# A change to a kernel

A Trainium2 kernel in Tile for eight cores. Each change is traced through the code before it is run; then its result is given, and at the end why.

## The inputs

From the reference program:

~~~python
D_MODEL = 2048
BATCH = 1
SEQ = 512
DEPTH = 1
CHUNK = 64
Q_BLOCK = 128
HEAD_DIM = 128
N_HEADS_TOTAL = D_MODEL // HEAD_DIM
N_MEM_HEADS = 4
N_FOX_HEADS = (N_HEADS_TOTAL - N_MEM_HEADS) // 2
N_GDN_HEADS = N_HEADS_TOTAL - N_MEM_HEADS - N_FOX_HEADS
FOX_W = N_FOX_HEADS * HEAD_DIM
GDN_W = N_GDN_HEADS * HEAD_DIM
MEM_W = N_MEM_HEADS * HEAD_DIM
MIX_W = FOX_W + GDN_W + MEM_W
MEM_LEN = 256
CONV_WIDTH = 4
FF_DIM = -(-8 * D_MODEL // (3 * 256)) * 256
NORM_EPS = 1e-6
_SIZES = (FOX_W, FOX_W, FOX_W, N_FOX_HEADS,
          3 * GDN_W, GDN_W, N_GDN_HEADS, N_GDN_HEADS,
          MEM_W)
IN_COLS = sum(_SIZES)
SPLITS = tuple(int(s) for s in np.cumsum(_SIZES)[:-1])
kernel_name = "hymba_fox_gdn_memory_layer"
_drawn_inputs = setup_float32
def setup_float32(seed: int = 0) -> dict:
    key = jax.random.key(0)
    ks = jax.random.split(key, 24)
    nrm = lambda k, shape, s: jax.random.normal(k, shape, jnp.float32) * s
    gain = lambda k, shape: 1.0 + 0.02 * jax.random.normal(k, shape, jnp.float32)
    dt = jnp.exp(jax.random.uniform(ks[9], (DEPTH, N_GDN_HEADS), jnp.float32,
                                    minval=math.log(1e-3), maxval=math.log(1e-1)))
    return {
        "x": nrm(ks[0], (BATCH, SEQ, D_MODEL), 1.0),
        "mem": nrm(ks[1], (BATCH, MEM_LEN, D_MODEL), 1.0),
        "norm_mix": gain(ks[2], (DEPTH, D_MODEL)),
        "w_in": nrm(ks[3], (DEPTH, D_MODEL, IN_COLS), D_MODEL ** -0.5),
        "fox_f_bias": 2.0 + 0.1 * jax.random.normal(ks[4], (DEPTH, N_FOX_HEADS), jnp.float32),
        "fox_q_norm": gain(ks[5], (DEPTH, HEAD_DIM)),
        "fox_k_norm": gain(ks[6], (DEPTH, HEAD_DIM)),
        "gdn_conv": nrm(ks[7], (DEPTH, CONV_WIDTH, 3 * GDN_W), CONV_WIDTH ** -0.5),
        "gdn_a_log": jnp.log(jax.random.uniform(ks[8], (DEPTH, N_GDN_HEADS), jnp.float32, minval=1.0, maxval=16.0)),
        "gdn_dt_bias": dt + jnp.log(-jnp.expm1(-dt)),
        "gdn_out_norm": gain(ks[10], (DEPTH, HEAD_DIM)),
        "mem_norm": gain(ks[11], (DEPTH, D_MODEL)),
        "w_mem_kv": nrm(ks[12], (DEPTH, D_MODEL, 2 * MEM_W), D_MODEL ** -0.5),
        "mem_q_norm": gain(ks[13], (DEPTH, HEAD_DIM)),
        "mem_k_norm": gain(ks[14], (DEPTH, HEAD_DIM)),
        "w_out": nrm(ks[15], (DEPTH, MIX_W, D_MODEL), MIX_W ** -0.5),
        "norm_ffn": gain(ks[16], (DEPTH, D_MODEL)),
        "w_gate_up": nrm(ks[17], (DEPTH, D_MODEL, 2 * FF_DIM), D_MODEL ** -0.5),
        "w_down": nrm(ks[18], (DEPTH, FF_DIM, D_MODEL), FF_DIM ** -0.5),
    }
def setup_float32(seed=0):
    import zlib
    import numpy as np
    out = dict(_drawn_inputs(seed))
    spreads = {}
    factors = {'norm_mix': 3.78,
     'fox_f_bias': 109.816,
     'fox_q_norm': 8.0,
     'fox_k_norm': 8.0,
     'gdn_out_norm': 6.664,
     'mem_norm': 8.0,
     'mem_q_norm': 8.0,
     'mem_k_norm': 8.0,
     'norm_ffn': 11.683}
    for name, (base, spread) in spreads.items():
        noise = np.random.default_rng([zlib.crc32(name.encode()), seed]).standard_normal(out[name].shape)
        drawn = base * np.exp(spread * noise) if base else spread * noise
        out[name] = __import__('jax').numpy.asarray(drawn.astype(out[name].dtype))
    for name, factor in factors.items():
        out[name] = (out[name] * factor).astype(out[name].dtype)
    return out
def setup_inputs():
    return {k: jnp.asarray(v).astype(jnp.bfloat16) for k, v in setup_float32(0).items()}
~~~

## The kernel

This version passes the check below.

~~~python
import ml_dtypes
import numpy as np
from concourse import bass, mybir
F32 = mybir.dt.float32
BF = mybir.dt.bfloat16
ACT = mybir.ActivationFunctionType
ALU = mybir.AluOpType
AX = mybir.AxisListType
ALL = ("core_a", "core_b", "hbm")
GROUPS = [list(range(8))]
P = 128
D = 2048
KO = 16
T = 512
NT = 4
M = 256
FF = 5632
EPS = 1e-6
SCALE = 128.0 ** -0.5
LEVELS = (2, 4, 8, 16, 32, 64)
def input_shard_spec():
    return {
        "w_out": (None, None, ALL),
        "w_down": (None, None, ALL),
    }
def _constants():
    i = np.arange(P)
    j = i[:, None]
    t = i[None, :]
    f32 = np.concatenate([(j <= t), (j > t), np.ones((P, P))], axis=1).astype(np.float32)
    ident = np.eye(P)
    neg = -1e30
    mstrict = np.where(t > j, 0.0, neg)
    mfox = np.where(t <= j, 0.0, neg)
    def off(b):
        same = (j // (2 * b)) == (t // (2 * b))
        return -(same & ((j % (2 * b)) < b) & ((t % (2 * b)) >= b)).astype(np.float64)
    parts = [ident, mstrict, mfox, np.ones((P, P)), off(1), off(1).T] + [off(b) for b in LEVELS]
    return f32, np.concatenate(parts, axis=1).astype(ml_dtypes.bfloat16)
def kernel(tc, ins, outs):
    nc = tc.nc
    out = outs[0]
    pid = nc.partition_id()
    hd = pid % 6
    mh = pid // 2
    par = pid % 2
    x, mem, w_in, w_kv = ins["x"], ins["mem"], ins["w_in"], ins["w_mem_kv"]
    w_gu, w_dn, w_o = ins["w_gate_up"], ins["w_down"], ins["w_out"]
    cf_np, cb_np = _constants()
    cf_d = nc.inline_tensor(cf_np, name="const_f32")
    cb_d = nc.inline_tensor(cb_np, name="const_bf16")
    from contextlib import ExitStack
    es = ExitStack()
    res = es.enter_context(tc.sbuf_pool(name="res", bufs=1))
    def sb(shape, dt, name, pool=None, tag=None):
        return (pool or res).tile(shape, dt, name=name, tag=tag or name)
    idt = sb([P, P], BF, "idt")
    cb = sb([P, cb_np.shape[1] - P], BF, "cb")
    cf = sb([P, cf_np.shape[1]], F32, "cf")
    w_o_sb = sb([P, KO, 256], BF, "w_o_sb")
    x_own = sb([P, NT, 256], BF, "x_own")
    colsA = sb([P, 12], F32, "colsA")
    gmix = sb([P, 16], F32, "gmix")
    colsB = sb([P, 22], F32, "colsB")
    mh_t = sb([P, 2, 5120], BF, "mh_t")
    mix = [sb([P, 512], BF, f"mix{h}") for h in range(2)]
    mixm = sb([P, M], BF, "mixm")
    hT = [sb([P, 2, M], BF, f"hT{h}") for h in range(2)]
    hg = [sb([P, 2, M], BF, f"hg{h}") for h in range(2)]
    ssr = [sb([1, M], F32, f"ssr{h}") for h in range(2)]
    ssall = [sb([8, M], F32, f"ssall{h}") for h in range(2)]
    rbc = sb([P, 2, M], F32, "rbc")
    eps_t = sb([P, 1], F32, "eps_t")
    rot2 = es.enter_context(tc.sbuf_pool(name="rot2", bufs=2))
    ident = idt[:]
    ones_b = cb[:, 2 * P : 3 * P]
    mfox = cb[:, P : 2 * P]
    mstrict = cb[:, 0:P]
    tri = cf[:, 0:P]
    trigt = cf[:, P : 2 * P]
    ones_f = cf[:, 2 * P : 3 * P]
    foxg = mh_t[:, :, 0:2048].rearrange("p h (r f) -> p h r f", r=8)
    gdng = mh_t[:, :, 2048:4096].rearrange("p h (r f) -> p h r f", r=8)
    memg = mh_t[:, :, 4096:5120].rearrange("p h (r f) -> p h r f", r=8)
    hall = mh_t[:, :, 0:4096].rearrange("p h (r c t) -> p h r c t", r=8, c=2)
    hflat = mh_t[:].rearrange("p h f -> p (h f)")
    def negmask(l):
        return cb[:, (5 + l) * P : (6 + l) * P]
    nm1, nm1t = cb[:, 3 * P : 4 * P], cb[:, 4 * P : 5 * P]
    p1 = ExitStack()
    a1 = p1.enter_context(tc.sbuf_pool(name="a1", bufs=1))
    rot = p1.enter_context(tc.sbuf_pool(name="rot", bufs=2))
    def bank(tag, n):
        return es.enter_context(tc.psum_pool(name="ps_" + tag, bufs=n)), tag
    SM, AT, PJ, TA, FR = bank("sm", 2), bank("at", 1), bank("pj", 2), bank("ta", 1), bank("fr", 2)
    def ps(pool, dt=F32):
        return pool[0].tile([P, 512 if dt == F32 else 1024], dt, name=pool[1])
    def flat2(ap):
        return ap.rearrange("p a b -> p (a b)")
    def order(later, earlier):
        tc.add_manual_dep(
            later.ins, earlier.ins.name,
            mybir.DependencyInfo(mybir.DependencyClass.NoSync, mybir.DependencyReason.DATA), reason="issue order",
        )
    def after(later, earlier):
        tc.add_manual_dep(
            later.ins, earlier.ins.name,
            mybir.DependencyInfo(mybir.DependencyClass.Sync, mybir.DependencyReason.DATA), reason="late load",
        )
    ld0 = nc.scalar.add_instruction(
        mybir.InstLoadActFuncSet(name=nc.get_next_instruction_name(), ins=[], outs=[], act_func_set_id=6)
    )
    def act_fn(out_, in_, fn, **kw):
        i = nc.scalar.activation(out_, in_, fn, **kw)
        if fn in (ACT.Ln, ACT.Exp):
            order(i, ld0)
        return i
    w_g3 = [sb([P, KO, P], BF, f"w_g3{s}", a1) for s in range(3)]
    raw = sb([P, 3, T + 3], BF, "raw", a1)
    diag = sb([P, 12, P], BF, "diag", a1)
    xs_t = [sb([P, 2, 384], BF, f"xs{h}", a1) for h in range(2)]
    x_sb = [None, sb([P, 2, D], BF, "x_sb1", a1)]
    memT = sb([P, KO, P], BF, "memT", a1)
    w_nat = sb([P, KO, 146], BF, "w_nat", a1)
    nat_t = [sb([P, 2, 3, P], BF, f"nat{h}", a1) for h in range(2)]
    x_sb[0] = sb([P, 2, D], BF, "x_sb0", a1)
    w_fv = sb([P, KO, P], BF, "w_fv", a1)
    xT = sb([P, KO, T], BF, "xT", a1)
    rowsA = sb([12, P], BF, "rowsA", a1)
    rowsG = sb([16, P], BF, "rowsG", a1)
    rowsB = sb([22, P], BF, "rowsB", a1)
    nc.scalar.dma_start(out=rowsG[:], in_=ins["norm_mix"][0, :].rearrange("(k p) -> k p", p=P))
    nc.scalar.dma_start(out=idt[:], in_=cb_d[:, 0:P])
    for t in range(NT):
        nc.sync.dma_start(out=x_sb[t // 2][:, t % 2, :], in_=x[0, t * P : (t + 1) * P, :])
    gq = 2310
    for s in range(3):
        nc.gpsimd.dma_start(
            out=rowsA[4 * s : 4 * s + 4, :], in_=ins["gdn_conv"][0, :, bass.ds(hd * P + 768 * s, P)]
        )
    hs = sb([P, 4, 6], BF, "hs", a1)
    nc.gpsimd.memset(hs[:], 0.0)
    for k, n in ((0, "fox_f_bias"), (1, "gdn_dt_bias"), (3, "gdn_a_log")):
        nc.gpsimd.dma_start(
            out=hs[:, k], in_=ins[n][0:1, :].partition_broadcast(P).rearrange("p a b -> p (a b)")
        )
    nc.gpsimd.dma_start(out=rowsB[4:20, :], in_=ins["mem_norm"][0, :].rearrange("(k p) -> k p", p=P))
    def wload(tile_ap, src, off, width):
        return nc.sync.dma_start(
            out=tile_ap, in_=src[0, :, bass.ds(off, width)].rearrange("(k p) c -> p k c", p=P)
        )
    for k, n in enumerate(("fox_q_norm", "fox_k_norm", "mem_q_norm", "mem_k_norm")):
        nc.sync.dma_start(out=rowsB[k : k + 1, :], in_=ins[n][0:1, :])
    for s in range(3):
        wload(w_g3[s][:], w_in, hd * P + (gq + 768 * s), P)
    nc.sync.dma_start(out=cf[:], in_=cf_d[:, :])
    for c0, n, src in ((128, 6, 2304), (134, 12, 5382)):
        nc.sync.dma_start(
            out=w_nat[:, :, c0 : c0 + n], in_=w_in[0, :, src : src + n].rearrange("(k p) c -> p k c", p=P)
        )
    wload(w_nat[:, :, 0:128], w_in, hd * P + 4614, P)
    nc.sync.dma_start(out=cb[:], in_=cb_d[:, P:])
    nc.gpsimd.dma_start(
        out=rowsB[20:22, :], in_=ins["norm_ffn"][0, bass.ds(pid * 256, 256)].rearrange("(k p) -> k p", p=P)
    )
    ogain = sb([P, P], BF, "ogain", a1)
    nc.gpsimd.dma_start(
        out=ogain[:], in_=ins["gdn_out_norm"][0:1, :].partition_broadcast(P).rearrange("p a b -> p (a b)")
    )
    w_fq = sb([P, 2, KO, P], BF, "w_fq", a1, tag="x_sb0")
    w_mkv = sb([P, 2, KO, P], BF, "w_mkv", a1, tag="x_sb1")
    mem_sb = sb([P, D], BF, "mem_sb", a1)
    w_mq = sb([P, KO, P], BF, "w_mq", a1)
    nc.sync.dma_start(out=mem_sb[:], in_=mem[0, bass.ds(par * P, P), :])
    wload(w_mkv[:, 0], w_kv, mh * P, P)
    wload(w_mkv[:, 1], w_kv, mh * P + 512, P)
    wload(w_mq[:], w_in, mh * P + 5394, P)
    wload(w_fq[:, 0], w_in, hd * P, P)
    wload(w_fq[:, 1], w_in, hd * P + 768, P)
    wload(w_fv[:], w_in, hd * P + 1536, P)
    nc.sync.dma_start(out=x_own[:], in_=x[0, :, bass.ds(pid * 256, 256)].rearrange("(t p) c -> p t c", p=P))
    nc.sync.dma_start(out=w_o_sb[:], in_=w_o[0].rearrange("(k p) c -> p k c", p=P))
    def load_gu(dst, q, off):
        return nc.sync.dma_start(
            out=dst,
            in_=w_gu[0, 1024 * q : 1024 * q + 1024, bass.ds(pid * 640 + off, 640)].rearrange("(k p) c -> p k c", p=P),
        )
    nc.vector.memset(eps_t[:], EPS)
    junk = sb([P, P], BF, "junk", a1)
    junkf = sb([P, P], BF, "junkf", a1)
    def rstd_of(ss, n, width, inv):
        r = rot.tile([P, width], F32, name=f"rstd{n}")
        act_fn(r[:], ss, ACT.Ln, bias=eps_t[:], scale=inv)
        act_fn(r[:], r[:], ACT.Exp, scale=-0.5)
        return r
    def rms_diag(src, nt, nm, behind=None, behind_a=None):
        ss = sb([P, 2, nt], F32, "ss" + nm, a1)
        sj = sb([P, 2, 1024], BF, "sj" + nm, a1, tag="pT")
        for t in range(nt):
            a = nc.scalar.activation(sj[:, 0], src[:, t, 0:1024], ACT.Square, accum_out=ss[:, 0, t : t + 1])
            i = nc.vector.tensor_tensor_reduce(
                sj[:, 1], src[:, t, 1024:2048], src[:, t, 1024:2048], 1.0, 0.0, ALU.mult, ALU.add,
                ss[:, 1, t : t + 1],
            )
            if behind is not None:
                order(i, behind)
                order(a, behind_a)
        s2 = sb([P, nt], F32, "s2" + nm, a1)
        nc.vector.tensor_tensor(s2[:], ss[:, 0], ss[:, 1], ALU.add)
        r = rstd_of(s2[:], "x", nt, 1.0 / D)
        dg = sb([P, nt, P], BF, "dg" + nm, a1)
        for t in range(nt):
            nc.vector.tensor_scalar(dg[:, t], ident, r[:, t : t + 1], None, op0=ALU.mult)
        return dg
    def norm_T(src, dg, dst, gain, nt, pools):
        w = nt * P
        ne = 512 // w
        for k2 in range(KO // ne):
            pt = ps(pools[k2 % len(pools)])
            for e in range(ne):
                k = ne * k2 + e
                for t in range(nt):
                    nc.tensor.matmul(
                        pt[:, e * w + t * P : e * w + (t + 1) * P], lhsT=src[:, t, k * P : (k + 1) * P],
                        rhs=dg[:, t], start=True, stop=True,
                    )
            pv = pt[:].rearrange("p (e t) -> p e t", e=ne)
            g2 = gain[:, ne * k2 : ne * k2 + ne]
            if k2 % 2 == 0:
                last = nc.vector.tensor_tensor(
                    dst[:, ne * k2 : ne * k2 + ne], pv, g2.unsqueeze(2).to_broadcast([P, ne, w]), ALU.mult
                )
            else:
                for e in range(ne):
                    nc.scalar.activation(dst[:, ne * k2 + e], pv[:, e], ACT.Copy, scale=g2[:, e : e + 1])
        return last
    pt = ps(PJ, BF)
    nc.tensor.transpose(pt[:, 0:16], rowsG[:], ident[0:16, 0:16])
    nc.vector.tensor_copy(gmix[:], pt[:, 0:16])
    dgx = [rms_diag(x_sb[h], 2, f"x{h}") for h in range(2)]
    TP = (SM, FR, AT, TA, SM, FR)
    ev0 = norm_T(x_sb[0], dgx[0], xT[:, :, 0:M], gmix, 2, TP)
    pt = ps(PJ, BF)
    nc.tensor.transpose(pt[:, 0:12], rowsA[:], ident[0:12, 0:12])
    order(nc.vector.tensor_copy(colsA[:], pt[:, 0:12]), ev0)
    for k in range(12):
        nc.gpsimd.tensor_scalar(diag[:, k], ident, colsA[:, k : k + 1], None, op0=ALU.mult)
    pt = ps(TA, BF)
    nc.tensor.transpose(pt[:, 0:22], rowsB[:], ident[0:22, 0:22])
    order(nc.vector.tensor_copy(colsB[:], pt[:, 0:22]), ev0)
    hsf = sb([P, 24], F32, "hsf", a1)
    sgn = sb([P, 18], F32, "sgn", a1)
    nc.gpsimd.memset(sgn[:], -1.0)
    nc.gpsimd.memset(sgn[:, 6:12], 1.0)
    nc.gpsimd.tensor_copy(hsf[:], hs[:].rearrange("p a b -> p (a b)"))
    ea = sb([P, 1], F32, "ea", a1)
    nc.vector.memset(raw[:, :, 0:3], 0.0)
    tot = sb([P, NT + 1], F32, "tot", a1)
    nc.vector.memset(tot[:, 0:1], 0.0)
    crow = sb([P, T], F32, "crow", a1)
    qk_f = sb([P, 2, T], F32, "qk_f", a1)
    v_fox = sb([P, NT, P], BF, "v_fox", a1)
    pT = sb([P, NT, T], BF, "pT", a1)
    bm = sb([P, 3, P], BF, "bm", a1)
    st = sb([P, NT, P], BF, "st", a1)
    states = [None, bm[:, 0], st[:, 1], st[:, 2]]
    def allgather(pairs):
        outs_ = [o for o, _, _ in pairs]
        with tc.collective(replica_groups=GROUPS, shared_outs=outs_, sems=1) as cc:
            (recv,) = cc.sems
            inc = 0
            for o, i, pat in pairs:
                inc += cc.remote_dma_broadcast_einops(o, i, remote_sem=recv, repeat=pat)
            cc.wait_inc(recv, inc, acquire=outs_)
    def gates_proj(h, G):
        def g(shape, dt, name):
            return sb(shape, dt, f"{name}{h}", a1)
        zs = g([P, 2, P], BF, "zs")
        yy = g([P, 2, 18], F32, "yy")
        pj = ps(PJ)
        pv = pj[:].rearrange("p (t c) -> p t c", t=2)[:, :, 0:146]
        for e in range(2):
            t = 2 * h + e
            for k in range(KO):
                nc.tensor.matmul(
                    pv[:, e], lhsT=xT[:, k, t * P : (t + 1) * P], rhs=w_nat[:, k], start=(k == 0), stop=(k == KO - 1)
                )
        nc.vector.tensor_tensor(
            yy[:], pv[:, :, 128:146], hsf[:, 0:18].unsqueeze(1).to_broadcast([P, 2, 18]), ALU.add
        )
        nc.vector.tensor_scalar(zs[:], pv[:, :, 0:128], -40.0, None, op0=ALU.max)
        G.update(zs=zs, yy=yy)
    def gates(h, G):
        def g(shape, dt, name):
            return sb(shape, dt, f"{name}{h}", a1)
        zs, yy = G["zs"], G["yy"]
        ay, spa = g([P, 2, 18], F32, "ay"), g([P, 2, 18], F32, "spa")
        nc.vector.tensor_tensor(yy[:], yy[:], sgn[:].unsqueeze(1).to_broadcast([P, 2, 18]), ALU.mult)
        nc.vector.scalar_tensor_tensor(ay[:], yy[:], -1.0, yy[:], op0=ALU.mult, op1=ALU.max)
        act_fn(ay[:], ay[:], ACT.Exp, scale=-1.0)
        ay_i = act_fn(ay[:], ay[:], ACT.Ln, bias=1.0)
        nc.vector.scalar_tensor_tensor(spa[:], yy[:], 0.0, ay[:], op0=ALU.max, op1=ALU.add)
        sp = g([P, 3, 2], F32, "sp")
        nc.vector.tensor_copy(
            sp[:].rearrange("p c t -> p t c"),
            spa[:].rearrange("p t (c h) -> p t c h", h=6)[:, :, :, bass.ds(hd, 1)].rearrange("p t c o -> p t (c o)"),
        )
        if h == 0:
            ea6 = sb([P, 6], F32, "ea6", a1)
            order(act_fn(ea6[:], hsf[:, 18:24], ACT.Exp), ay_i)
            nc.vector.tensor_copy(ea[:], ea6[:, bass.ds(hd, 1)])
        gt, beta = g([P, 2], F32, "gt"), g([P, 2], F32, "beta")
        nc.vector.tensor_scalar(gt[:], sp[:, 1], ea[:], -1.0, op0=ALU.mult, op1=ALU.mult)
        G["beta_i"] = act_fn(beta[:], sp[:, 2], ACT.Exp, scale=-1.0)
        pc = ps(FR)
        G["pc"] = nc.tensor.matmul(pc[:, 0:2], lhsT=tri, rhs=gt[:], start=True, stop=True)
        nc.tensor.matmul(pc[:, 2:4], lhsT=trigt, rhs=gt[:], start=True, stop=True)
        nc.tensor.matmul(pc[:, 4:6], lhsT=ones_f, rhs=gt[:], start=True, stop=True)
        nc.tensor.matmul(pc[:, 6:8], lhsT=ones_f, rhs=sp[:, 0], start=True, stop=True)
        ec, ngc = g([P, 6], F32, "ec"), g([P, 2], F32, "ngc")
        act_fn(ec[:], pc[:, 0:6], ACT.Exp)
        nc.vector.tensor_scalar(ngc[:], pc[:, 0:2], -1.0, None, op0=ALU.mult)
        for e in range(2):
            c = 2 * h + e
            nc.vector.tensor_tensor(tot[:, c + 1 : c + 2], tot[:, c : c + 1], pc[:, 6 + e : 7 + e], ALU.add)
        gb = sb([P, 2, P], F32, "gb", a1)
        G["gb"] = nc.vector.tensor_copy(gb[:], gt[:].unsqueeze(2).to_broadcast([P, 2, P]))
        dd = g([P, 2, 2, P], BF, "dd")
        pd = ps(FR)
        for e in range(2):
            o_ = pd[:, e * P : (e + 1) * P]
            G[f"pd{e}"] = nc.tensor.matmul(o_, lhsT=gb[:, e], rhs=tri, start=True, stop=False)
            nc.tensor.matmul(o_, lhsT=ident, rhs=mstrict, start=False, stop=True)
            act_fn(dd[:, e, 0], o_, ACT.Exp, bias=ngc[:, e : e + 1])
            nc.vector.tensor_tensor(dd[:, e, 1], dd[:, e, 0], ident, ALU.add)
        pt = ps(FR, BF)
        ddT = g([P, 2, P], BF, "ddT")
        for e in range(2):
            nc.tensor.transpose(pt[:, e * P : (e + 1) * P], dd[:, e, 0], ident)
        nc.vector.tensor_copy(flat2(ddT[:]), pt[:, 0:M])
        sz = sb([P, M], F32, f"sz{h}", a1, tag="gb")
        gz = G["gz"] = g([P, 2, P], BF, "gz")
        act_fn(sz[:], flat2(zs[:]), ACT.Exp, scale=-1.0)
        act_fn(sz[:], sz[:], ACT.Ln, bias=1.0)
        act_fn(flat2(gz[:]), sz[:], ACT.Exp, scale=-1.0)
        nc.gpsimd.tensor_tensor(zs[:], zs[:], ogain[:].unsqueeze(1).to_broadcast([P, 2, P]), ALU.mult)
        nc.gpsimd.tensor_tensor(gz[:], gz[:], zs[:], ALU.mult)
        G.update(ddT=ddT, beta=beta, ec=ec, dd=dd, sp=sp)
    def key_bias(h, G):
        gf = sb([P, 2, P], F32, "gf", a1, tag="gb")
        nc.vector.tensor_copy(gf[:], G["sp"][:, 0].unsqueeze(2).to_broadcast([P, 2, P]))
        pr = ps(TA)
        for e in range(2):
            c = 2 * h + e
            nc.tensor.matmul(pr[:, e * P : (e + 1) * P], lhsT=gf[:, e], rhs=tri, start=True, stop=True)
            nc.vector.tensor_scalar(
                crow[:, c * P : (c + 1) * P], pr[:, e * P : (e + 1) * P], tot[:, c : c + 1], 1.0 / SCALE,
                op0=ALU.add, op1=ALU.mult,
            )
    proj_mm = []
    def gdn_proj(h):
        for s in range(3):
            pj = ps(PJ)
            for k in range(KO):
                i = nc.tensor.matmul(
                    pj[:, 0:M], lhsT=w_g3[s][:, k], rhs=xT[:, k, h * M : (h + 1) * M],
                    start=(k == 0), stop=(k == KO - 1),
                )
                proj_mm.append(i)
            (nc.vector.tensor_copy if s == 1 else nc.scalar.copy)(
                raw[:, s, 3 + h * M : 3 + (h + 1) * M], pj[:, 0:M]
            )
    def gdn_conv(h, G):
        def g(shape, dt, name):
            return sb(shape, dt, f"{name}{h}", a1)
        xs, sil = xs_t[h], g([P, 2, 384], BF, "sil")
        s4 = G["s4"] = sil[:].rearrange("p t (s c) -> p t s c", c=P)
        ss4 = g([P, 2, 2], F32, "ss4")
        for e in range(2):
            t = 2 * h + e
            pv_ = ps(FR)
            for s in range(3):
                for j in range(4):
                    nc.tensor.matmul(
                        pv_[:, s * P : (s + 1) * P], lhsT=raw[:, s, t * P + j : t * P + j + P],
                        rhs=diag[:, 4 * s + j], start=(j == 0), stop=(j == 3),
                    )
            nc.vector.tensor_scalar(xs[:, e], pv_[:, 0:384], -40.0, None, op0=ALU.max)
            sg = rot.tile([P, 384], F32, name="sgf")
            sgb = rot.tile([P, 384], BF, name="sgbf")
            act_fn(sg[:], xs[:, e], ACT.Exp, scale=-1.0)
            act_fn(sg[:], sg[:], ACT.Ln, bias=1.0)
            act_fn(sgb[:], sg[:], ACT.Exp, scale=-1.0)
            nc.vector.tensor_tensor(sil[:, e], xs[:, e], sgb[:], ALU.mult)
            nc.vector.tensor_tensor_reduce(
                junkf[:], s4[:, e, 0], s4[:, e, 0], 1.0, 0.0, ALU.mult, ALU.add, ss4[:, e, 0:1]
            )
            nc.scalar.activation(sg[:, 0:P], s4[:, e, 1], ACT.Square, accum_out=ss4[:, e, 1:2])
        G["r4"] = rstd_of(flat2(ss4[:]), f"qk{h}", 4, 1.0)
    def gdn_front(h, G, BK):
        def g(shape, dt, name):
            return sb(shape, dt, f"{name}{h}", a1)
        beta, ec, s4 = G["beta"], G["ec"], G["s4"]
        egc, ekd = ec[:, 0:2], ec[:, 2:4]
        r42 = G["r4"][:].rearrange("p (t s) -> p t s", s=2)
        rq, rk = r42[:, :, 0], r42[:, :, 1]
        rkb = g([P, 4, 2], F32, "rkb")
        nc.vector.tensor_tensor(rkb[:, 0], rk, beta[:], ALU.mult)
        nat = nat_t[h]
        vk, kd, nqg = g([P, 2, 2, P], BF, "vk"), g([P, 2, P], BF, "kd"), g([P, 2, P], BF, "nqg")
        kqT, ua, lo = g([P, 2, 3, P], BF, "kqT"), g([P, 2, 2, P], BF, "ua"), g([P, 2, P], BF, "lo")
        def scl(o, i, r, r2=None):
            if r2 is None:
                nc.vector.tensor_scalar(o, i, r, None, op0=ALU.mult)
            else:
                nc.vector.tensor_scalar(o, i, r, r2, op0=ALU.mult, op1=ALU.mult)
        pt = ps(BK, BF)
        for e in range(2):
            qs, ks = s4[:, e, 0], s4[:, e, 1]
            scl(nat[:, e, 0], ks, rk[:, e : e + 1])
            scl(nat[:, e, 1], ks, rkb[:, 0, e : e + 1])
            scl(nat[:, e, 2], qs, rq[:, e : e + 1], SCALE)
            for s in range(3):
                i = nc.tensor.transpose(pt[:, (3 * e + s) * P : (3 * e + s + 1) * P], nat[:, e, s], ident)
                G.setdefault("nT", []).append(i)
            (nc.scalar.copy if e == 0 else nc.vector.tensor_copy)(flat2(kqT[:, e]), pt[:, e * 384 : (e + 1) * 384])
        pa, pl = ps(BK), ps(BK)
        for e in range(2):
            nc.tensor.matmul(pl[:, e * P : (e + 1) * P], lhsT=kqT[:, e, 1], rhs=kqT[:, e, 0], start=True, stop=True)
            nc.tensor.matmul(
                pa[:, e * M : (e + 1) * M], lhsT=kqT[:, e, 0], rhs=flat2(kqT[:, e, 1:3]), start=True, stop=True
            )
        nc.vector.tensor_tensor(flat2(lo[:]), pl[:, 0:M], flat2(G["ddT"][:]), ALU.mult)
        nc.vector.tensor_tensor(
            ua[:].rearrange("p a b c -> p (a b c)"), pa[:], G["dd"][:].rearrange("p a b c -> p (a b c)"), ALU.mult
        )
        G.update(vk=vk, kd=kd, nqg=nqg, ua=ua, lo=lo, rkb=rkb, rk=rk, rq=rq)
    def gdn_scale(h, G):
        beta, s4, rkb, rk, rq = G["beta"], G["s4"], G["rkb"], G["rk"], G["rq"]
        egc, ekd = G["ec"][:, 0:2], G["ec"][:, 2:4]
        nc.vector.tensor_tensor(rkb[:, 1], rkb[:, 0], egc, ALU.mult)
        nc.vector.tensor_tensor(rkb[:, 2], rk, ekd, ALU.mult)
        nc.vector.scalar_tensor_tensor(rkb[:, 3], rq, -SCALE, egc, op0=ALU.mult, op1=ALU.mult)
        for e in range(2):
            qs, ks, vs = s4[:, e, 0], s4[:, e, 1], s4[:, e, 2]
            for o_, i_, r_ in (
                (G["vk"][:, e, 0], vs, beta[:, e : e + 1]), (G["vk"][:, e, 1], ks, rkb[:, 1, e : e + 1]),
                (G["kd"][:, e], ks, rkb[:, 2, e : e + 1]), (G["nqg"][:, e], qs, rkb[:, 3, e : e + 1]),
            ):
                nc.gpsimd.tensor_scalar(o_, i_, r_, None, op0=ALU.mult)
    def gdn_back(h, G, BK):
        def g(shape, dt, name):
            return sb(shape, dt, f"{name}{h}", a1)
        ua, lo = G["ua"], G["lo"]
        xt = [g([P, 2, 2, P], BF, f"xt{i}_") for i in range(2)]
        idb = ident.unsqueeze(1).to_broadcast([P, 2, P])
        for s, src_, m_ in ((0, ua[:, :, 0], nm1), (1, lo[:], nm1t)):
            nc.vector.tensor_tensor(xt[0][:, :, s], src_, m_.unsqueeze(1).to_broadcast([P, 2, P]), ALU.mult)
            nc.vector.tensor_tensor(xt[0][:, :, s], xt[0][:, :, s], idb, ALU.add)
        pa, p_t = ps(BK), ps(BK)
        for l in range(len(LEVELS)):
            src, dst = xt[l % 2], xt[(l + 1) % 2]
            last = l == len(LEVELS) - 1
            for e in range(2):
                nc.tensor.matmul(pa[:, e * P : (e + 1) * P], lhsT=lo[:, e], rhs=src[:, e, 0], start=True, stop=True)
            pn = rot.tile([P, 2, P], BF, name=f"pn{h}")
            nc.vector.tensor_tensor(
                pn[:], pa[:, 0:M].rearrange("p (a b) -> p a b", b=P),
                negmask(l).unsqueeze(1).to_broadcast([P, 2, P]), ALU.mult,
            )
            for e in range(2):
                nc.tensor.matmul(
                    pa[:, M + e * P : M + (e + 1) * P], lhsT=src[:, e, 1], rhs=pn[:, e], start=True, stop=True
                )
            nc.vector.tensor_tensor(
                dst[:, :, 0], pa[:, M:512].rearrange("p (a b) -> p a b", b=P), src[:, :, 0], ALU.add
            )
            if not last:
                for e in range(2):
                    o_ = p_t[:, e * P : (e + 1) * P]
                    nc.tensor.matmul(o_, lhsT=ident, rhs=src[:, e, 1], start=True, stop=False)
                    nc.tensor.matmul(o_, lhsT=pn[:, e], rhs=src[:, e, 1], start=False, stop=True)
                nc.scalar.copy(dst[:, :, 1], p_t[:, 0:M].rearrange("p (a b) -> p a b", b=P))
        G["xf"] = xt[len(LEVELS) % 2]
    def gdn_tail(h, G, BK):
        def g(shape, dt, name):
            return sb(shape, dt, f"{name}{h}", a1)
        ua, vk, kd, nqg, xf = (G[n] for n in ("ua", "vk", "kd", "nqg", "xf"))
        egl = G["ec"][:, 4:6]
        uw, rt, mt = g([P, 2, 2, P], BF, "uw"), g([P, 2, P], BF, "rt"), g([P, 2, P], BF, "mt")
        pu = ps(BK)
        for e in range(2):
            nc.tensor.matmul(
                pu[:, e * 256 : (e + 1) * 256], lhsT=xf[:, e, 0], rhs=flat2(vk[:, e]), start=True, stop=True
            )
            nc.scalar.copy(flat2(uw[:, e]), pu[:, e * 256 : (e + 1) * 256])
        pb = ps(BK)
        slot = iter(range(4))
        def nxt():
            k = next(slot)
            return pb[:, k * P : (k + 1) * P]
        for e in range(2):
            c = 2 * h + e
            if c < 3:
                o_ = nxt()
                nc.tensor.matmul(o_, lhsT=kd[:, e], rhs=uw[:, e, 0], start=True, stop=True)
                nc.vector.tensor_copy(bm[:, c], o_)
            if c in (1, 2):
                o_ = nxt()
                nc.tensor.matmul(o_, lhsT=uw[:, e, 1], rhs=kd[:, e], start=True, stop=True)
                nc.vector.scalar_tensor_tensor(
                    mt[:, e], ident, egl[:, e : e + 1], o_, op0=ALU.mult, op1=ALU.subtract
                )
            if c > 0:
                o_ = nxt()
                nc.tensor.matmul(o_, lhsT=uw[:, e, 1], rhs=ua[:, e, 1], start=True, stop=False)
                nc.tensor.matmul(o_, lhsT=nqg[:, e], rhs=ident, start=False, stop=True)
                nc.scalar.mul(rt[:, e], o_, -1.0)
        po = ps(BK)
        for e in range(2):
            c = 2 * h + e
            o_ = po[:, e * P : (e + 1) * P]
            nc.tensor.matmul(o_, lhsT=ua[:, e, 1], rhs=uw[:, e, 0], start=True, stop=(c == 0))
            if c > 0:
                nc.tensor.matmul(o_, lhsT=rt[:, e], rhs=states[c], start=False, stop=True)
            if c in (1, 2):
                o_ = po[:, M : M + P]
                nc.tensor.matmul(o_, lhsT=mt[:, e], rhs=states[c], start=True, stop=False)
                nc.tensor.matmul(o_, lhsT=ident, rhs=bm[:, c], start=False, stop=True)
                nc.vector.tensor_copy(st[:, c], o_)
        sso = g([P, 2], F32, "sso")
        for e in range(2):
            nc.scalar.activation(junk[:], po[:, e * P : (e + 1) * P], ACT.Square, accum_out=sso[:, e : e + 1])
        ro = rstd_of(sso[:], "o", 2, 1.0 / P)
        om = g([P, 2, P], BF, "om")
        pt = ps(BK, BF)
        for e in range(2):
            nc.vector.scalar_tensor_tensor(
                om[:, e], po[:, e * P : (e + 1) * P], ro[:, e : e + 1], G["gz"][:, e], op0=ALU.mult, op1=ALU.mult
            )
            G[f"om{e}"] = nc.tensor.transpose(pt[:, e * P : (e + 1) * P], om[:, e], ident)
        nc.vector.tensor_copy(mix[h][:, M : 2 * M], pt[:, 0:M])
    def head_norm(psrc, dst, gcol, width):
        sqq = rot.tile([P, M], BF, name="sqq")
        nc.scalar.activation(sqq[:, 0:width], psrc, ACT.Square)
        pn_ = ps(AT)
        nc.tensor.matmul(pn_[:, 0:width], lhsT=ones_b, rhs=sqq[:, 0:width], start=True, stop=True)
        r = rot.tile([P, M], F32, name="rr")
        act_fn(r[:, 0:width], pn_[:, 0:width], ACT.Ln, bias=eps_t[:], scale=1.0 / P)
        act_fn(r[:, 0:width], r[:, 0:width], ACT.Exp, scale=-0.5)
        nc.vector.scalar_tensor_tensor(
            dst, psrc, colsB[:, gcol : gcol + 1], r[:, 0:width], op0=ALU.mult, op1=ALU.mult
        )
    sm_T = []
    def softmax_T(psc, width, dst, nblk, add=None):
        mx = rot.tile([P, 1], F32, name="mx")
        if add is None:
            nc.vector.tensor_reduce(mx[:], psc, axis=AX.X, op=ALU.max)
        else:
            sc = rot.tile([P, 512], F32, name="sc")
            nc.vector.tensor_tensor_reduce(sc[:, 0:width], psc, add, 1.0, -3.0e38, ALU.add, ALU.max, mx[:])
            psc = sc[:, 0:width]
        nc.vector.tensor_scalar(mx[:], mx[:], -SCALE, None, op0=ALU.mult)
        pe = rot.tile([P, 512], BF, name="pef")
        sm_ = rot.tile([P, 1], F32, name="sm_")
        act_fn(pe[:, 0:width], psc, ACT.Exp, bias=mx[:], scale=SCALE, accum_out=sm_[:])
        nc.vector.reciprocal(sm_[:], sm_[:])
        nc.vector.tensor_scalar(pe[:, 0:width], pe[:, 0:width], sm_[:], None, op0=ALU.mult)
        pt = ps(TA, BF)
        for b in range(nblk):
            sm_T.append(nc.tensor.transpose(pt[:, b * P : (b + 1) * P], pe[:, b * P : (b + 1) * P], ident))
        nc.any.tensor_copy(dst, pt[:, 0:width].rearrange("p (a b) -> p a b", b=P))
    def fox_qk():
        for s in range(2):
            pj = ps(PJ)
            for k in range(KO):
                nc.tensor.matmul(pj[:], lhsT=w_fq[:, s, k], rhs=xT[:, k], start=(k == 0), stop=(k == KO - 1))
            nc.scalar.copy(qk_f[:, s], pj[:])
            for h in range(2):
                hs_ = slice(h * M, (h + 1) * M)
                head_norm(qk_f[:, s, hs_], qk_f[:, s, hs_], s, M)
    v_bank = []
    def fox_v(h):
        if h == 0:
            v_bank.append(ps(PJ))
        pj = v_bank[0]
        for t in (2 * h, 2 * h + 1):
            for k in range(KO):
                nc.tensor.matmul(
                    pj[:, t * P : (t + 1) * P], lhsT=xT[:, k, t * P : (t + 1) * P], rhs=w_fv[:, k],
                    start=(k == 0), stop=(k == KO - 1),
                )
        nc.scalar.copy(flat2(v_fox[:, 2 * h : 2 * h + 2]), pj[:, h * M : (h + 1) * M])
    av_mm = []
    def fox_scores(h):
        banks, offs = ([ps(PJ)] * 2, (0, P)) if h == 0 else ([ps(PJ), ps(PJ)], (0, 0))
        args = []
        for e in range(2):
            i = 2 * h + e
            w = (i + 1) * P
            psc = banks[e][:, offs[e] : offs[e] + w]
            i_mm = nc.tensor.matmul(
                psc, lhsT=qk_f[:, 0, i * P : (i + 1) * P], rhs=qk_f[:, 1, 0:w], start=True, stop=False
            )
            if i == 3:
                order(i_mm, av_mm[-1])
            nc.tensor.matmul(psc[:, i * P : w], lhsT=ident, rhs=mfox, start=False, stop=True)
            args.append((psc, w, pT[:, 0 : i + 1, i * P : (i + 1) * P], i + 1, crow[:, 0:w]))
        for a in args:
            softmax_T(*a)
    def fox_av(h):
        for e in range(2):
            i = 2 * h + e
            pav = ps(AT)
            for j in range(i + 1):
                mm = nc.tensor.matmul(
                    pav[:, 0:P], lhsT=v_fox[:, j], rhs=pT[:, j, i * P : (i + 1) * P],
                    start=(j == 0), stop=(j == i),
                )
                av_mm.append(mm)
            nc.scalar.copy(mix[h][:, e * P : (e + 1) * P], pav[:, 0:P])
    q_m = sb([P, 2, P], F32, "q_m", a1)
    kg = sb([P, 8, P], F32, "kg", a1, tag="mem_sb")
    vg = sb([P, 8, P], BF, "vg", a1)
    def mem_kv():
        norm_T(mem3, dgm, memT, colsB[:, 4:20], 1, (TA, AT))
        k_m = sb([P, P], F32, "k_m", a1)
        v_m = sb([P, P], BF, "v_m", a1)
        pj = ps(TA)
        for k in range(KO):
            nc.tensor.matmul(pj[:, 0:P], lhsT=w_mkv[:, 0, k], rhs=memT[:, k], start=(k == 0), stop=(k == KO - 1))
        head_norm(pj[:, 0:P], k_m[:], 3, P)
        pj = ps(TA)
        for k in range(KO):
            nc.tensor.matmul(pj[:, 0:P], lhsT=memT[:, k], rhs=w_mkv[:, 1, k], start=(k == 0), stop=(k == KO - 1))
        nc.scalar.copy(v_m[:], pj[:, 0:P])
        allgather([(kg[:], k_m[:], "R p f -> S p R f"), (vg[:], v_m[:], "R p f -> S p R f")])
    def mem_q():
        pj = ps(PJ)
        xh = xT[:].rearrange("p k (h t) -> p k h t", h=2)
        for k in range(KO):
            nc.tensor.matmul(
                pj[:, 0:M].rearrange("p (h t) -> p h t", h=2), lhsT=w_mq[:, k], rhs=xh[:, k, :, bass.ds(par * P, P)],
                start=(k == 0), stop=(k == KO - 1),
            )
        nc.scalar.copy(flat2(q_m[:]), pj[:, 0:M])
        head_norm(flat2(q_m[:]), flat2(q_m[:]), 2, M)
    pTm = sb([P, 4, P], BF, "pTm", a1)
    def mem_scores():
        psc = ps(TA)
        p3 = psc[:].rearrange("p (h m) -> p h m", h=2)
        for h in range(2):
            nc.tensor.matmul(
                p3[:, h], lhsT=q_m[:, h], rhs=flat2(kg[:])[:, bass.ds(mh * M, M)], start=True, stop=True
            )
        mx = rot.tile([P, 2], F32, name="mxm")
        nc.vector.tensor_reduce(mx[:], p3, axis=AX.X, op=ALU.max)
        nc.vector.tensor_scalar(mx[:], mx[:], -SCALE, None, op0=ALU.mult)
        pe = rot.tile([P, 2, M], BF, name="pe")
        sm_ = rot.tile([P, 2], F32, name="smm")
        for h in range(2):
            act_fn(pe[:, h], p3[:, h], ACT.Exp, bias=mx[:, h : h + 1], scale=SCALE, accum_out=sm_[:, h : h + 1])
        nc.vector.reciprocal(sm_[:], sm_[:])
        pt = ps(TA, BF)
        for h in range(2):
            nc.vector.tensor_scalar(pe[:, h], pe[:, h], sm_[:, h : h + 1], None, op0=ALU.mult)
            for j in range(2):
                nc.tensor.transpose(
                    pt[:, (2 * h + j) * P : (2 * h + j + 1) * P], pe[:, h, j * P : (j + 1) * P], ident
                )
        nc.any.tensor_copy(flat2(pTm[:]), pt[:, 0:512])
    def mem_av():
        pav = ps(TA)
        for h in range(2):
            for j in range(2):
                nc.tensor.matmul(
                    pav[:, h * P : (h + 1) * P], lhsT=flat2(vg[:])[:, bass.ds(mh * M + j * P, P)],
                    rhs=pTm[:, 2 * h + j], start=(j == 0), stop=(j == 1),
                )
        nc.scalar.copy(mixm[:], pav[:, 0:M])
    phs, sqs, pre_mm = {}, {}, []
    def out_pre(h, BK):
        phs[h] = [ps(BK), ps(BK)]
        for ct in range(2):
            ph = phs[h][ct]
            for q in range(2):
                nc.tensor.matmul(
                    ph[:, q * P : (q + 1) * P], lhsT=x_own[:, 2 * h + q, ct * P : (ct + 1) * P],
                    rhs=ident, start=(q == 0), stop=False,
                )
        for b in range(6, 16):
            for ct in range(2):
                o2 = phs[h][ct][:, 0:M]
                if b < 12:
                    rhs = gdng[:, h, b - 6]
                else:
                    o2 = o2.rearrange("p (a b) -> p a b", a=2)
                    rhs = memg[:, h, 2 * (b - 12) : 2 * (b - 12) + 2]
                pre_mm.append(
                    nc.tensor.matmul(
                        o2, lhsT=w_o_sb[:, b, ct * P : (ct + 1) * P], rhs=rhs, start=False, stop=False
                    )
                )
    post_mm = []
    def out_post(h, behind=None):
        sqs[h] = rot2.tile([P, 512], BF, name="sqh")
        for ct in range(2):
            ph = phs[h][ct]
            for b in range(6):
                i = nc.tensor.matmul(
                    ph[:, 0:M], lhsT=w_o_sb[:, b, ct * P : (ct + 1) * P], rhs=foxg[:, h, b],
                    start=False, stop=(b == 5),
                )
                post_mm.append(i)
                if behind is not None and ct + b == 0:
                    order(i, behind)
            nc.scalar.activation(sqs[h][:, ct * M : (ct + 1) * M], ph[:, 0:M], ACT.Square)
            nc.vector.tensor_scalar(
                hg[h][:, ct], ph[:, 0:M], colsB[:, 20 + ct : 21 + ct], None, op0=ALU.mult
            )
            nc.vector.tensor_copy(hT[h][:, ct], ph[:, 0:M])
    sq_mm = {}
    def h_gather(h):
        sqh, pq = sqs[h], phs[h][0]
        for ct in range(2):
            sq_mm[h] = nc.tensor.matmul(
                pq[0:1, M:512], lhsT=ones_b[:, 0:1], rhs=sqh[:, ct * M : (ct + 1) * M], start=(ct == 0), stop=(ct == 1)
            )
            sq_mm.setdefault((h, "first"), sq_mm[h])
        nc.vector.tensor_copy(ssr[h][:], pq[0:1, M:512])
        allgather([(hall[:, h], hg[h][:], "R p c t -> S p R c t"), (ssall[h][:], ssr[h][:], "R p t -> S (R p) t")])
    def ffn_rstd(h, bank_):
        pr2 = ps(bank_)
        nc.tensor.matmul(pr2[:, 0:M], lhsT=ones_f[0:8, :], rhs=ssall[h][:], start=True, stop=True)
        act_fn(rbc[:, h], pr2[:, 0:M], ACT.Ln, bias=eps_t[:], scale=1.0 / D)
        return act_fn(rbc[:, h], rbc[:, h], ACT.Exp, scale=-0.5)
    def part_gather(*parts):
        allgather([(o, i, "R p f -> S p R f") for o, i in parts])
    G0, G1 = {}, {}
    gdn_proj(0)
    norm_T(x_sb[1], dgx[1], xT[:, :, M:T], gmix, 2, TP)
    gdn_conv(0, G0)
    gates_proj(0, G0)
    gates_proj(1, G1)
    gates(0, G0)
    gdn_front(0, G0, SM)
    gdn_scale(0, G0)
    gdn_proj(1)
    order(G0["pc"], proj_mm[48 + 15])
    order(G0["nT"][0], proj_mm[48 + 21])
    order(G0["nT"][3], proj_mm[48 + 25])
    order(G0["pd0"], proj_mm[48 + 23])
    gdn_conv(1, G1)
    gates(1, G1)
    mem3 = mem_sb[:].unsqueeze(1)
    dgm = rms_diag(mem3, 1, "m", G0["gb"], G0["beta_i"])
    mem_kv()
    gdn_back(0, G0, SM)
    gdn_tail(0, G0, SM)
    mem_q()
    gdn_front(1, G1, FR)
    gdn_scale(1, G1)
    gdn_back(1, G1, FR)
    key_bias(0, G0)
    key_bias(1, G1)
    mem_scores()
    mem_av()
    fox_qk()
    fox_v(0)
    fox_scores(0)
    gdn_tail(1, G1, FR)
    fox_v(1)
    part_gather((gdng[:, 0], mix[0][:, M:]), (memg[:, 0], mixm[:, 0:P]), (memg[:, 1], mixm[:, P:]))
    fox_av(0)
    fox_scores(1)
    part_gather((foxg[:, 0], mix[0][:, 0:M]))
    part_gather((gdng[:, 1], mix[1][:, M:]))
    out_pre(0, SM)
    order(sm_T[3], pre_mm[9])
    order(G1["om0"], pre_mm[9])
    fox_av(1)
    out_post(0)
    order(sm_T[6], post_mm[-1])
    h_gather(0)
    out_pre(1, FR)
    part_gather((foxg[:, 1], mix[1][:, 0:M]))
    p1.close()
    a2 = es.enter_context(tc.sbuf_pool(name="a2", bufs=1, reuse_waits="tile"))
    w_g_lo = sb([P, 8, 640], BF, "w_g_lo", a2)
    w_u_lo = sb([P, 8, 640], BF, "w_u_lo", a2)
    w_u_hi = sb([P, 8, 640], BF, "w_u_hi", a2)
    w_g_hi = sb([P, 8, 640], BF, "w_g_hi", a2)
    act = [sb([P, 5, M], BF, f"act{h}", a2) for h in range(2)]
    acte = sb([P, M], BF, "acte", a2)
    load_gu(w_g_lo[:], 0, 0)
    load_gu(w_u_lo[:], 0, FF)
    load_gu(w_u_hi[:], 1, FF)
    load_gu(w_g_hi[:], 1, 0)
    w_ge_sb = sb([P, KO, P], BF, "w_ge_sb", a2)
    w_ue_sb = sb([P, KO, P], BF, "w_ue_sb", a2)
    w_d_sb = sb([P, 44, 256], BF, "w_d_sb", a2)
    act_g0 = sb([P, 8, 5, M], BF, "act_g0", a2)
    acta_g = sb([P, 8, 3, M], BF, "acta_g", a2)
    actb_g = sb([P, 8, 2, M], BF, "actb_g", a2)
    acte_g = sb([P, 8, M], BF, "acte_g", a2)
    last_mm = [None]
    def gate_up_mm(wg, wu, rhs_of, behind=None):
        pg = ps(PJ)
        for s, w in enumerate((wg, wu)):
            for k in range(KO):
                last_mm[0] = nc.tensor.matmul(
                    pg[:, s * M : (s + 1) * M], lhsT=w(k), rhs=rhs_of(k), start=(k == 0), stop=(k == KO - 1)
                )
                if behind is not None and s + k == 0:
                    order(last_mm[0], behind)
                if behind is not None and s == 1 and k == 5:
                    order(sq_mm[1, "first"], last_mm[0])
        return pg
    def gate_up_act(pg, rb, dst):
        gs = rot2.tile([P, M], BF, name="gs")
        us = rot2.tile([P, M], BF, name="us")
        sg = rot2.tile([P, M], F32, name="sg")
        sgb = rot2.tile([P, M], BF, name="sgb")
        nc.vector.tensor_tensor(gs[:], pg[:, 0:M], rb, ALU.mult)
        nc.vector.tensor_tensor(us[:], pg[:, M:512], rb, ALU.mult)
        nc.vector.tensor_scalar(gs[:], gs[:], -40.0, None, op0=ALU.max)
        act_fn(sg[:], gs[:], ACT.Exp, scale=-1.0)
        act_fn(sg[:], sg[:], ACT.Ln, bias=1.0)
        act_fn(sgb[:], sg[:], ACT.Exp, scale=-1.0)
        nc.vector.tensor_tensor(us[:], gs[:], us[:], ALU.mult)
        nc.vector.tensor_tensor(dst, sgb[:], us[:], ALU.mult)
    for h in range(2):
        for j in range(5):
            if h == 0 and j == 1:
                out_post(1, last_mm[0])
                h_gather(1)
            if h == 0 and j == 3:
                late_i = ffn_rstd(1, AT)
                for q in range(2):
                    after(
                        nc.sync.dma_start(
                            out=w_d_sb[:, 22 * q : 22 * q + 22],
                            in_=w_dn[0, 2816 * q : 2816 * q + 2816, :].rearrange("(k p) c -> p k c", p=P),
                        ),
                        late_i,
                    )
            fc = slice(j * P, (j + 1) * P)
            pg = gate_up_mm(
                lambda k: w_g_lo[:, k, fc] if k < 8 else w_g_hi[:, k - 8, fc],
                lambda k: w_u_lo[:, k, fc] if k < 8 else w_u_hi[:, k - 8, fc],
                lambda k: hall[:, h, k // 2, k % 2],
                post_mm[-1] if h == 0 and j == 1 else None,
            )
            if h == 0 and j == 0:
                late_i = ffn_rstd(0, AT)
                after(wload(w_ge_sb[:], w_gu, mh * P + 5120, P), late_i)
                after(wload(w_ue_sb[:], w_gu, mh * P + (5120 + FF), P), late_i)
            gate_up_act(pg, rbc[:, h], act[h][:, j])
            if h == 1 and j == 2:
                pg = gate_up_mm(
                    lambda k: w_ge_sb[:, k], lambda k: w_ue_sb[:, k],
                    lambda k: hflat[:, bass.ds(par * 5120 + k * M, M)],
                )
                gate_up_act(pg, flat2(rbc[:])[:, bass.ds(par * M, M)], acte[:])
            if h == 0 and j == 4:
                allgather([(act_g0[:], act[0][:], "R p j t -> S p R j t")])
            if h == 1 and j == 2:
                allgather([(acta_g[:], act[1][:, 0:3], "R p j t -> S p R j t"), (acte_g[:], acte[:], "R p t -> S p R t")])
            if h == 1 and j == 4:
                allgather([(actb_g[:], act[1][:, 3:5], "R p j t -> S p R j t")])
    osend = sb([P, 2, 2, 256], BF, "osend", a2)
    oall = [sb([P, 8, 256], BF, f"oall{t}", a2) for t in range(NT)]
    prev = None
    for tt, ct0, ct1 in ((0, 0, 2), (1, 0, 2), (2, 0, 2), (3, 0, 1), (3, 1, 2)):
        h, q = tt // 2, tt % 2
        tr = slice(q * P, (q + 1) * P)
        cs = slice(ct0 * P, ct1 * P)
        po = ps(PJ)
        if h == 0:
            terms = [(act_g0[:, r, j, tr], r * 5 + j) for r in range(8) for j in range(5)]
        else:
            terms = [(acta_g[:, r, j, tr], r * 5 + j) for r in range(8) for j in range(3)]
            terms += [(actb_g[:, r, j, tr], r * 5 + 3 + j) for r in range(8) for j in range(2)]
        extra = [(acte_g[:, 2 * b + h, tr], 40 + b) for b in range(4)]
        terms = terms + extra if h == 0 else extra + terms
        for n, (lhs, kb) in enumerate(terms):
            i = nc.tensor.matmul(po[:, cs], lhsT=lhs, rhs=w_d_sb[:, kb, cs], start=(n == 0), stop=False)
            if n == 0 and prev is not None:
                order(i, prev)
        for ct in range(ct0, ct1):
            prev = nc.tensor.matmul(
                po[:, ct * P : (ct + 1) * P], lhsT=hT[h][:, ct, tr], rhs=ident, start=False, stop=(ct == ct1 - 1)
            )
        nc.vector.tensor_copy(osend[:, h, q, cs], po[:, cs])
        allgather([(oall[tt][:, :, cs], osend[:, h, q, cs], "R p c -> S p R c")])
        if ct1 == 2:
            nc.sync.dma_start(
                out=out[0, tt * P : (tt + 1) * P, :].rearrange("p (r c) -> p r c", r=8), in_=oall[tt][:]
            )
    es.close()
~~~

## The check

Each version is built for the chip and then run in the instruction-level simulator with its race detector on. The run must end, and the outputs must be finite and agree with the reference within bounds. A version can fail by a data race, a semaphore race, a deadlock, NaN or inf, wrong values, a read of memory that it has not written, or a refusal by the build. The simulator fills memory that was never written with NaN and refuses most reads of bytes that still belong to an earlier tile. Tile gives a tile its slot at its first write; tiles of one tag take their slots in the order in which the code first writes them, while other ready work may be reordered; a deadlock over slots is found when the kernel is built. The race detector takes semaphore waits and drains, with what follows from them, as order. Queue order serves between TensorE's matmuls and transposes, except in the row-tile case below; on another engine it does not order a compute instruction's write after an earlier compute instruction's read, whatever the distance. It also counts as data races, when nothing orders them, two engines on one PSUM bank and 32-partition quadrant, reads included; two matmuls from different row tiles of one tiling mode into one bank and quadrant; and two Pool instructions in which different Q7 cores both read or both write the same 16 partitions, the cores being counted from each operand's start partition. A wait on an engine's compute instruction covers its earlier compute instructions. Most reads of SBUF or PSUM bytes last written under another tensor's name are refused, padding included.

## Change 1, to the kernel above

~~~diff
--- before.py
+++ after.py
@@ -701,7 +701,7 @@
                         o2, lhsT=w_o_sb[:, b, ct * P : (ct + 1) * P], rhs=rhs, start=False, stop=False
                     )
                 )
-    post_mm = []
+    post_mm, hT_i = [], {}
     def out_post(h, behind=None):
         sqs[h] = rot2.tile([P, 512], BF, name="sqh")
         for ct in range(2):
@@ -718,7 +718,7 @@
             nc.vector.tensor_scalar(
                 hg[h][:, ct], ph[:, 0:M], colsB[:, 20 + ct : 21 + ct], None, op0=ALU.mult
             )
-            nc.vector.tensor_copy(hT[h][:, ct], ph[:, 0:M])
+            hT_i[h, ct] = nc.vector.tensor_copy(hT[h][:, ct], ph[:, 0:M])
     sq_mm = {}
     def h_gather(h):
         sqh, pq = sqs[h], phs[h][0]
@@ -727,7 +727,8 @@
                 pq[0:1, M:512], lhsT=ones_b[:, 0:1], rhs=sqh[:, ct * M : (ct + 1) * M], start=(ct == 0), stop=(ct == 1)
             )
             sq_mm.setdefault((h, "first"), sq_mm[h])
-        nc.vector.tensor_copy(ssr[h][:], pq[0:1, M:512])
+        ssr_i = nc.vector.tensor_copy(ssr[h][:], pq[0:1, M:512])
+        order(hT_i[h, 1], ssr_i)
         allgather([(hall[:, h], hg[h][:], "R p c t -> S p R c t"), (ssall[h][:], ssr[h][:], "R p t -> S (R p) t")])
     def ffn_rstd(h, bank_):
         pr2 = ps(bank_)
@@ -776,11 +777,13 @@
     part_gather((foxg[:, 0], mix[0][:, 0:M]))
     part_gather((gdng[:, 1], mix[1][:, M:]))
     out_pre(0, SM)
-    order(sm_T[3], pre_mm[9])
+    order(sm_T[3], pre_mm[19])
     order(G1["om0"], pre_mm[9])
+    order(pre_mm[13], G1["om1"])
     fox_av(1)
     out_post(0)
     order(sm_T[6], post_mm[-1])
+    order(av_mm[3], post_mm[-1])
     h_gather(0)
     out_pre(1, FR)
     part_gather((foxg[:, 1], mix[1][:, 0:M]))
~~~

### Trace

1. The diff, hunk by hunk.
 - `post_mm, hT_i = [], {}`: a Python dict.
 - `hT_i[h, ct] = nc.vector.tensor_copy(...)`: keeps the VectorE handle that reads bank `phs[h][ct]` and writes `hT[h]`.
 - `order(hT_i[h, 1], ssr_i)`: a NoSync edge between two VectorE copies, for h=0 and h=1.
 - `sm_T[3]` now follows `pre_mm[19]` instead of `pre_mm[9]`; new edge `pre_mm[13]` after `G1["om1"]`.
 - `order(av_mm[3], post_mm[-1])`: a new TensorE edge.
 No tile, semaphore, shape or operand is added.

2. Do all names and indices exist when used? `out_post(h)` precedes `h_gather(h)` for both h, so `hT_i[h, 1]` is set. `out_pre(0)` appends 10 values of b times 2 = 20 entries, so index 19 is b=15, ct=1, and 13 is b=12, ct=1. `gdn_tail(1)` ran earlier and set `G[f"om{e}"]` for e=0,1. `av_mm` gets 1+2 entries from `fox_av(0)` and 3+4 from `fox_av(1)`, so `av_mm[3]` is the first matmul of i=2. After `out_post(0)`, `post_mm[-1]` is entry 11. `sm_T` gets 1+2, then 3+4 entries, so `sm_T[3]` starts i=2 and `sm_T[6]` starts i=3. All indices resolve.

3. Does an edge join two engines with NoSync, giving an order without a wait? `pre_mm`, `om1`, `sm_T`, `av_mm` and `post_mm` are all TensorE; `hT_i` and `ssr_i` are both `nc.vector`. Each edge stays on its own queue, and data dependencies still receive their own waits from the framework.

4. Can `order(hT_i[h, 1], ssr_i)` close a cycle? `ssr_i` reads `phs[h][0]` columns 256 to 511, written by the two `sq_mm`. Those need both Squares (ScalarE) and, through the shared bank, the ct=0 readers: Square, `hg`, `hT_i[h, 0]`. The edge delays ct=1, whose source is the other bank `phs[h][1]`. Had it named ct=0, `sq_mm` would wait for its own successor. With ct=1 nothing ahead of `ssr_i` needs it: the gather sends `hg` and `ssr`, while `hT` is first read in the last loop.

5. For h=1 there is a longer chain: `order(sq_mm[1, "first"], last_mm[0])` puts `sq_mm` after the j=1 gate/up matmul at s=1, k=5. Does that matmul need `hT_i[1, 1]`? It reads `hall[:, 0]` and the `w_g`/`w_u` tiles, and takes a PJ bank; two PJ slots hold j=0 and the last fox score bank, neither read by `hT_i`. It follows `post_mm[-1]` of `out_post(1)`, a matmul upstream of the copy. The FR bank held longer by the late copy has no later `ps(FR)` user; SM likewise for h=0. No cycle.

6. The `pre_mm` edges: `om0` after `pre_mm[9]`, `pre_mm[13]` after `om1`, `sm_T[3]` after `pre_mm[19]`. `om1` needs `gdn_tail(1)`: FR banks, `G1` tiles, `st`. Does that tail need `pre_mm[13]` or later? Its gz, rstd and FR slots come from earlier code. `pre_mm[10..12]` are free to run before or after; the first eleven need only the first gather, formed from `mix[0][:, M:]` and `mixm`. The later entries need `memg`, from that same gather. So 9, om0, om1, 13, 19, `sm_T[3]` is a line.

7. Could another core's gather hang on `sm_T[3]`? The first gather needs `gdn_tail(0)` and `mem_av`; the next needs `fox_av(0)`, fed by `sm_T[0..2]`; the third needs `gdn_tail(1)`. None needs `fox_scores(1)`. TA has one slot, and `sm_T[3]`'s tile comes after `mem_av` and `fox_scores(0)`, with nothing but the i=3 transpose tile after it.

8. `av_mm[3]` after `post_mm[11]`: the post matmuls need `foxg[:, 0]`, hence `fox_av(0)` on every core. `fox_av(1)` feeds `mix[1][:, 0:M]`, gathered later. AT's single slot is free after `fox_av(0)`, and the post matmuls use SM. `sm_T[6]` already waits for the same matmul; its PJ score bank for i=3 needs only `av_mm[2]`.

9. PSUM accumulation: can `om1` between `pre_mm[9]` and `pre_mm[13]` spoil SM sums? It writes an FR bank, and the PSUM page of the Trainium skill confines the bit clearing to the written bank and quadrants. The `sq_mm` start clears bank `phs[h][0]` only after its readers, while the delayed copy reads another bank.

10. Weighing: only issue order moves, and the graph stays acyclic. The riskiest new access is the late read of `phs[1][1]` by `hT_i[1, 1]`; it is closed because `pq` is `phs[h][0]` and no later tile takes FR. The forecast is a pass, with a little doubt over unseen scheduling.

Verdict before the run: it passes the check (chance of passing: 90 in 100).

### Result

The version passed the check.

## Why change 1 passed

A near version deadlocked:

~~~text
concourse.bass_interp.DeadlockException: Deadlock detected!
Core 0, ins I-1502, InstTensorCopy from kernel.py::721 deadlocked waiting for instruction I-1514, InstTensorCopy from kernel.py::730 to start in instruction I-1502
Core 0, ins I-1511, InstTensorCopy from kernel.py::721 deadlocked waiting for instruction I-1514, InstTensorCopy from kernel.py::730 to start in instruction I-1511
Core 0, ins I-1512, InstMatmult from kernel.py::726 deadlocked waiting for instruction I-1502, InstTensorCopy from kernel.py::721 to complete in instruction I-1512
[cut]
~~~

From that version to this one:

~~~diff
--- before.py
+++ after.py
@@ -729,6 +729,5 @@
             sq_mm.setdefault((h, "first"), sq_mm[h])
         ssr_i = nc.vector.tensor_copy(ssr[h][:], pq[0:1, M:512])
-        for ct in range(2):
-            order(hT_i[h, ct], ssr_i)
+        order(hT_i[h, 1], ssr_i)
         allgather([(hall[:, h], hg[h][:], "R p c t -> S p R c t"), (ssall[h][:], ssr[h][:], "R p t -> S (R p) t")])
     def ffn_rstd(h, bank_):
~~~

The weak place is `order(hT_i[h, 1], ssr_i)`. `ssr_i` reads `pq[0:1, M:512]`, which the two sum matmuls write, and `pq` is `phs[h][0]`. `hT_i[h, 0]` reads columns 0 to M of that same bank. The rule, from the code together with Tile's same-bank serialization of two engines, is that a matmul into a bank waits for an earlier VectorE read of that bank. So a copy of ct=0 may not be placed behind `ssr_i`. The ct=1 copy reads `phs[h][1]`, and `hT` is first needed in the last loop, so nothing ahead of `ssr_i` waits for it.

The near version looped `order(hT_i[h, ct], ssr_i)` over both ct. Its message shows two links of the circle: matmul I-1512 waits for copy I-1502 to complete, and I-1502 waits for copy I-1514 to start. I-1514, from line 730, is `ssr_i`. Between the two copies from line 721, I-1502 and I-1511, lie eight numbers, which fit the six matmuls, the Square and the `hg` scaling of ct=1, so I-1502 is the ct=0 copy. The link back, `ssr_i` needing the sum matmul, is in the code and falls beyond the cut. I-1511, the ct=1 copy, only queues behind I-1514. The passing line drops the ct=0 edge. The moved TensorE edges form no circle: of the gathers, `pre_mm[13]` and `pre_mm[19]` read only the first `part_gather`, and neither `om0` nor `om1` waits for an entry past `pre_mm[9]`.

On a chip. No chip run of this version is shown, and a pass in the simulator leaves that open.

The trace in hindsight. The forecast was right. Step 4 decided it: it saw that naming ct=0 would make `sq_mm` wait for its own successor, which the near run then showed.

Step 6 miscounts in "the first eleven need only the first gather", since all twenty entries read only the first `part_gather` and the split it means falls after twelve: b from 6 to 11 with two ct gives twelve entries, 0 to 11, that read `gdng`; the remaining eight read `memg`.

Step 8 is false in "needs only `av_mm[2]`": the i=3 score bank also needs a free slot of the two PJ banks, earlier held by `v_bank` and the bank of `fox_scores(0)`, and it needs `qk_f`. Neither error touches the cause.

The pass settles the doubt over unseen scheduling for this check.

To carry over. When a manual order edge moves a PSUM reader behind a later copy, list the matmuls that the later copy depends on and check whether any writes the bank that the moved reader still reads, even in other columns.
